# A change to a kernel

A Trainium2 kernel in raw Bass. Each change is traced through the code before it is run; then its result is given, and at the end why.

## The inputs

From the reference program:

~~~python
D_MODEL = 2048
BATCH = 1
SEQ = 256
DEPTH = 1
GRID_W = 64
CTX_LEN = 256
HEAD_DIM = 128
NA_HEADS = 8
RET_HEADS = 8
NA_WIDTH = NA_HEADS * HEAD_DIM
RET_WIDTH = RET_HEADS * HEAD_DIM
MIX_WIDTH = NA_WIDTH + RET_WIDTH
WIN_ROWS = 8
WIN_COLS = 16
RET_CHUNK = 128
ROPE_BASE = 10000.0
N_EXPERTS = 16
EXPERT_FF = 1024
CAPACITY_FACTOR = 2
N_MOD = 6
EPS = 1e-6
NEG_INF = -1e30
KV_COLS = 2 * NA_WIDTH + 2 * RET_WIDTH
IN_COLS = KV_COLS + NA_WIDTH + 2 * RET_WIDTH
LAT_SPLITS = (NA_WIDTH, 2 * NA_WIDTH, 2 * NA_WIDTH + RET_WIDTH, KV_COLS, KV_COLS + NA_WIDTH, KV_COLS + NA_WIDTH + RET_WIDTH)
CTX_KV_SPLITS = (NA_WIDTH, 2 * NA_WIDTH, 2 * NA_WIDTH + RET_WIDTH)
CTX_Q_SPLITS = (NA_WIDTH, NA_WIDTH + RET_WIDTH)
kernel_name = 'hybrid_natten_retention_ecmoe_dit_block'
_drawn_inputs = setup_inputs
def setup_inputs(seed: int = 0) -> dict:
    key = jax.random.key(seed)
    ks = jax.random.split(key, 24)
    f32 = jnp.float32
    def nrm(k, shape, scale):
        return jax.random.normal(k, shape, f32) * scale
    gamma0 = 1.0 - 2.0 ** (-5.0 - jnp.arange(RET_HEADS, dtype=f32))
    decay_logit = jnp.log(gamma0) - jnp.log1p(-gamma0)
    return {
        'x': nrm(ks[0], (BATCH, SEQ, D_MODEL), 1.0),
        'c': nrm(ks[1], (BATCH, D_MODEL), 1.0),
        'ctx': nrm(ks[2], (BATCH, CTX_LEN, D_MODEL), 1.0),
        'c_ctx': nrm(ks[3], (D_MODEL,), 1.0),
        'w_mod': nrm(ks[4], (DEPTH, D_MODEL, N_MOD * D_MODEL), 0.5 * D_MODEL ** -0.5),
        'b_mod': nrm(ks[5], (DEPTH, N_MOD * D_MODEL), 0.02),
        'norm_mix_w': 1.0 + nrm(ks[6], (DEPTH, D_MODEL), 0.02),
        'norm_ffn_w': 1.0 + nrm(ks[7], (DEPTH, D_MODEL), 0.02),
        'w_in': nrm(ks[8], (DEPTH, D_MODEL, IN_COLS), D_MODEL ** -0.5),
        'na_rpb': nrm(ks[9], (DEPTH, NA_HEADS, 2 * WIN_ROWS - 1, 2 * WIN_COLS - 1), 0.1),
        'ret_decay_fwd': decay_logit[None] + nrm(ks[10], (DEPTH, RET_HEADS), 0.1),
        'ret_decay_bwd': decay_logit[None] + nrm(ks[11], (DEPTH, RET_HEADS), 0.1),
        'ret_gn_w': 1.0 + nrm(ks[12], (DEPTH, RET_WIDTH), 0.02),
        'w_out': nrm(ks[13], (DEPTH, MIX_WIDTH, D_MODEL), MIX_WIDTH ** -0.5),
        'w_router': nrm(ks[14], (DEPTH, D_MODEL, N_EXPERTS), D_MODEL ** -0.5),
        'w_gate': nrm(ks[15], (DEPTH, N_EXPERTS, D_MODEL, EXPERT_FF), D_MODEL ** -0.5),
        'w_up': nrm(ks[16], (DEPTH, N_EXPERTS, D_MODEL, EXPERT_FF), D_MODEL ** -0.5),
        'w_down': nrm(ks[17], (DEPTH, N_EXPERTS, EXPERT_FF, D_MODEL), EXPERT_FF ** -0.5),
        'final_norm_w': 1.0 + nrm(ks[18], (D_MODEL,), 0.02),
    }
def setup_inputs(seed=0):
    import zlib
    import numpy as np
    out = dict(_drawn_inputs(seed))
    spreads = {}
    factors = {'b_mod': 3.121,
     'norm_mix_w': 8.0,
     'norm_ffn_w': 8.0,
     'na_rpb': 25.631,
     'ret_gn_w': 8.0,
     'final_norm_w': 8.061}
    for name, (base, spread) in spreads.items():
        noise = np.random.default_rng([zlib.crc32(name.encode()), seed]).standard_normal(out[name].shape)
        drawn = base * np.exp(spread * noise) if base else spread * noise
        out[name] = __import__('jax').numpy.asarray(drawn.astype(out[name].dtype))
    for name, factor in factors.items():
        out[name] = (out[name] * factor).astype(out[name].dtype)
    return out
~~~

## The kernel

This version passes the check below. Parts that the changes do not touch are left out, as marked.

~~~python
from contextlib import ExitStack
import concourse.bass as bass
import numpy as np
from concourse import mybir
F32 = mybir.dt.float32
F32R = mybir.dt.float32r
BF16 = mybir.dt.bfloat16
ALU = mybir.AluOpType
ACT = mybir.ActivationFunctionType
AX_X = mybir.AxisListType.X
P = 128
D = 2048
KC = D // P
SEQ = 256
# ... lines 15 to 19 left out
E = 16
FF = 1024
CAP = 32
FC = FF // P
COL = {"kn": 0, "vn": 1024, "kr": 2048, "vr": 3072, "qn": 4096, "qr": 5120, "gr": 6144}
BLOCKS = [(kind, g) for fam in (("kn", "qn", "vn"), ("kr", "qr", "vr", "gr")) for g in range(2) for kind in fam]
NB = len(BLOCKS)
NO = D // 512
MOD_BEFORE = 8
# ... lines 29 to 84 left out
def host_constants():
# ... lines 86 to 90 left out
    ident = np.eye(P)
# ... lines 92 to 100 left out
    stack = np.tile(np.eye(CAP), (4, 1))
# ... lines 102 to 105 left out
    spread = np.concatenate([np.tile(ident[:, 32 * e:32 * e + 32], (1, 4)) for e in range(4)], 1)
# ... lines 107 to 118 left out
def build(nc, x, x_cols, cond, w_mod_a, w_mod_b, b_row, w_in, rpb, w_out,
# ... lines 120 to 123 left out
    ring = at("ring", 0, [8, 2048])
# ... lines 125 to 140 left out
    h2n = at("h2n", 112, [2, D])
# ... lines 142 to 144 left out
    gup = at("gup", 144, [4, 512])
    sgate = at("sgate", 152, [FC, CAP])
    hT = at("hT", 153, [FC, CAP])
# ... lines 148 to 152 left out
    yy = at("yy", 160, [4, 512])
    spare = at("spare", 160, [4096])
    tmp = at("tmp", 172, [4, 512])
    tg = at("tg", 176, [SEQ])
    oha = at("oha", 177, [2, P])
    pb = at("pb", 180, [2, 512])
    gcur = at("gcur", 180, [SEQ])
    spread = at("spread", 181, [4, P])
# ... lines 161 to 168 left out
    fwb = at("fwb", 190, [D])
# ... lines 170 to 178 left out
    ones = more("ones", [P])
# ... lines 180 to 186 left out
    ss = more("ss", [8])
    rs = more("rs", [8])
# ... lines 189 to 196 left out
    ident = small[:, 0:128]
# ... lines 198 to 200 left out
    stack = small[:, 672:704]
# ... lines 202 to 221 left out
    bank = [es.enter_context(nc.psum_tensor(f"bank{i}", [P, 512], F32)) for i in range(8)]
    def sem(name):
        return es.enter_context(nc.semaphore(name))
# ... lines 225 to 235 left out
    out_done = sem("out_done")
# ... lines 237 to 259 left out
    shift_in, shift_pe = sem("shift_in"), sem("shift_pe")
    r_pe, r_dve, r_act = sem("r_pe"), sem("r_dve"), sem("r_act")
    lg_pe, lg_copied = sem("lg_pe"), sem("lg_copied")
    og_ok, og_pe, tg_ok = sem("og_ok"), sem("og_pe"), sem("tg_ok")
    down_begun = sem("down_begun")
    moe_used, gathered, xg_dve = sem("moe_used"), sem("gathered"), sem("xg_dve")
# ... lines 266 to 271 stand in the diff
    item_at = {it: n for n, it in enumerate(items)}
    slot, fill, fills, free_at = [], [], [0] * 12, [-99] * 12
    for n, item in enumerate(items):
        kind, b, q = item
        usable = [0, 1, 2, 3]
        if n < item_at["w", PAIRED, 0]:
# ... lines 278 to 297 left out
    before = {}
# ... lines 299 to 323 left out
    def slot_buf(s):
        return ring[:, s, :] if s < 8 else (ring_b if s < 10 else ring_c)[:, s % 2, :]
    def moe_item(g, ei, i):
        first = isinstance(g, int) and g == ei == 0
        if first and i == RING:
            return spare[:, :], spare_full, 16
        n = i if first and i < RING else i - 1
        d = moe_pairs[n % RING]
        return pair_buf(d), ring_full[2 * d], g * (16 * 8) + (fills[2 * d] + 16 * (2 * ei + n // RING + 1))
# ... lines 333 to 338 stand in the diff
    out_v = out[0].rearrange("(t p) d -> t p d", p=P)
    block = es.enter_context(nc.Block())
    @block.sync
    def _(sp):
        for j in range(4):
            sp.dma_start(xnT[:, 4 * j:4 * j + 4, :].rearrange("p k t -> p (k t)"), x_cols[j]).then_inc(tok_in[j], 16)
        for n, (kind, b, q) in enumerate(items):
            if fill[n] > 16:
                k0, b0, q0 = items[max(i for i in range(n) if slot[i] == slot[n])]
                if k0 == "mod" and b0 < MOD_BEFORE:
                    sp.wait_ge(mod_item_used, 4 * b0 + q0 + 1)
                elif k0 == "mod":
                    sp.wait_ge(mod_mac, KC * (b0 - MOD_BEFORE) + 2 * q0 + 2)
                else:
                    sp.wait_ge(lo_split, place(b0, 4 * q0 + 3) + 1)
            if kind == "mod" and b < MOD_BEFORE:
                src = w_mod_a[b, q]
            elif kind == "mod":
                src = w_mod_b[b - MOD_BEFORE, q]
            else:
                src = w_in[b, q] if b < NB else w_out[b - NB, q]
            sp.dma_start(slot_buf(slot[n]), src).then_inc(ring_full[slot[n]], 16)
        def expert_item(e, i, at_):
            d = moe_pairs[at_ % RING]
            src = (w_gate, w_up, w_down)[i // 4][bass.ds(e, 1), i % 4]
            sp.dma_start(pair_buf(d), src.rearrange("a p n -> (a p) n")).then_inc(ring_full[2 * d], 16)
        def last_down_item(j):
            s = 2 * moe_pairs[(7 + j // 2) % RING] + j % 2
            sp.dma_start(slot_buf(s), w_down_last[j]).then_inc(ring_full[s], 16)
        for i in range(RING):
            d = moe_pairs[i]
            if i == 0:
                sp.wait_ge(ret_out, 8)
                sp.wait_ge(ret_gated, 2)
            if d < 2:
                for s in (2 * d, 2 * d + 1):
                    _, b0, q0 = items[max(n for n in range(n_items) if slot[n] == s)]
                    sp.wait_ge(lo_split, place(b0, 4 * q0 + 3) + 1)
            if d == 4:
                sp.wait_ge(chunk_used, CHUNKS * (NB + NO))
            if d == 5:
                sp.wait_ge(r_pe, 1)
            expert_item(0, i, i)
        sp.wait_ge(h_sq, 2 * NO)
        sp.dma_start(spare[:, :], w_up[0, RING - 4]).then_inc(spare_full, 16)
        for n in range(RING + 1, 13):
            sp.wait_ge(moe_used, n - RING)
            expert_item(n // 12, n % 12, n - 1)
        with sp.Fori(0, E - 2) as e:
            for n in range(13, 25):
                sp.wait_ge(moe_used, e * 12 + (n - RING + 1))
                if n in (16, 20):
                    sp.sem_inc(down_begun, 1)
                expert_item(e + n // 12, n % 12, n - 1)
        for i in range(1, 8):
            sp.wait_ge(moe_used, 12 * (E - 1) + i - RING + 1)
            expert_item(E - 1, i, i - 1)
        for j in range(8):
# ... lines 397 to 410 stand in the diff
        def mod_item(i, q):
            if i >= 2 and q == 0:
                pe.wait_ge(mod_add, i - 1)
            wait_item(pe, ("mod", i, q))
            w = slot_buf(slot[item_at["mod", i, q]]).rearrange("p (k c) -> p k c", k=4)
            for quad in range(4):
                last = mm(bank[6 + i % 2][32 * quad:32 * quad + 32, :], csT[:, 4 * q + quad, :],
                          w[:, quad, :], start=q == 0, stop=q == 3)
            last.then_inc(mod_item_used, 1)
        def mod_sums(i):
            if i < MOD_BEFORE:
# ... lines 422 to 424 left out
                for j in range(4):
                    last = mm(bank[6 + i % 2][:, 2 * j:2 * j + 2], part[:, i % 2, P * j:P * j + P], sel, start=True, stop=True)
            else:
# ... lines 428 to 430 left out
                for half in range(2):
                    if (i - 4) // 2 in (2, 5):
                        quad = 2 * (i % 2) + half
                        last = mm(bank[7][32 * quad:32 * quad + 1, :], ones[:, 0:1], acc[:, 512 * half:512 * half + 512], start=True, stop=True)
                    else:
                        for i2 in range(4 * half, 4 * half + 4):
                            last = mm(bank[7][:, 2 * i2:2 * i2 + 2], acc[:, ffn_dims(i2)], ones[:, 0:2], start=True, stop=True)
            last.then_inc(mod_small, 1)
        def project(b, k, tiles=None):
# ... lines 440 to 447 left out
            for t in range(tiles_of(b)) if tiles is None else tiles:
# ... lines 449 to 451 left out
                cols = slice(P * t, P * t + P)
                if is_direct(b):
                    n = SEQ if BLOCKS[b][0] == "qn" else 2 * SEQ
                    to = ps[:, query_cols(b, t)] if BLOCKS[b][0] == "qn" else ps
                    shared = b == 1
                    mm(to, wh[:, cols], hi[:, k, 0:n], start=k == 0 and not (shared and t >= 2), stop=False)
                    mm(to, wl[:, cols], hi[:, k, 0:n], start=False, stop=False)
                    last = mm(to, wh[:, cols], lo[:, k, 0:n], start=False, stop=k == KC - 1 and not (shared and t < 2))
                else:
                    mm(ps, hi[:, k, cols], wh, start=k == 0, stop=False)
                    mm(ps, hi[:, k, cols], wl, start=False, stop=False)
                    last = mm(ps, lo[:, k, cols], wh, start=False, stop=k == KC - 1)
# ... lines 464 to 478 left out
        def na_scores(g, u):
# ... lines 480 to 486 left out
            mm(bank[4 + u % 2][:, :], qT[:, hh, P * qt:P * qt + P], kT[:, hh, :], start=True, stop=True).then_inc(na_score, 1)
# ... lines 488 to 495 left out
        def na_values(g, u):
# ... lines 497 to 504 left out
            for kt in range(4):
                last = mm(bank[7][:, 0:SEQ], vv[:, kt, P * (u // 2):P * (u // 2) + P], pT[:, (u // 2) % 2, kt, :],
                          start=kt == 0, stop=kt == 3)
            last.then_inc(na_out, 1)
        def ret_scores(g, hh):
# ... lines 510 to 515 left out
            for kt in range(4):
                last = mm(bank[4 + kt // 2][:, SEQ * (kt % 2):SEQ * (kt % 2) + SEQ], kT[:, hh, P * kt:P * kt + P],
                          qT[:, hh, :], start=True, stop=True)
            last.then_inc(ret_score, 1)
        def ret_values(g, hh):
# ... lines 521 to 529 left out
            for it in range(2):
                for kt in range(4):
                    last = mm(bank[6 + hh % 2][:, P * it:P * it + P], pT[:, hh % 2, kt, P * it:P * it + P],
                              vv[:, kt, P * hh:P * hh + P], start=kt == 0, stop=kt == 3)
            last.then_inc(ret_out, 1)
        def ret_turn(g):
            pe.wait_ge(ret_gated, g + 1)
            pe.wait_ge(mod_add, sums_by(10 + 4 * g, 8))
            for hh in range(4):
                for it in range(2):
                    last = nc.tensor.transpose(bank[6 + hh // 2][:, SEQ * (hh % 2) + P * it:SEQ * (hh % 2) + P * it + P],
                                               pb[:, it, P * hh:P * hh + P], ident)
            last.then_inc(ret_turned, 1)
        def row_on_all(m, quad, dst):
            return mm(dst, ones[32 * quad:32 * quad + 1, :], mrow[32 * quad:32 * quad + 1, m, :], start=True, stop=True)
        def token_sums(j):
            pe.wait_ge(folded, j + 1)
            for t in range(4):
                last = mm(bank[5][:, t:t + 1], stat[:, j, P * t:P * t + P], ones[:, 0:1], start=j == t == 0, stop=j == 3 and t == 3)
            last.then_inc(token_sq, 1)
# ... lines 550 to 558 stand in the diff
            token_sums(j)
            keep_clock(5 if j < 3 else 1)
        pe.wait_ge(c_act, 2)
        mod_item(0, 0)
        mod_item(0, 1)
        pe.wait_ge(diag_ok, 1)
        mm(bank[4][:, :], ones[:, :], diag, start=True, stop=True).then_inc(rstd_pe, 1)
        mod_item(0, 2)
        mod_item(0, 3)
        keep_clock(2)
        mod_sums(0)
        keep_clock(10)
# ... lines 571 to 583 left out
        def turn_stream(cb):
# ... lines 585 to 587 left out
            for t in range(2):
                pe.wait_ge(h_ready, 2 * cb + (2 if cb == NO - 1 else t + 1))
                for i in range(4):
                    k = 4 * cb + i
                    bk = bank[(0 if cb == NO - 1 else 6) + i // 2]
                    last = nc.tensor.transpose(bk[:, SEQ * (i % 2) + P * t:SEQ * (i % 2) + P * t + P],
                                               h[:, t, ffn_dims(k)], ident)
            last.then_inc(h_turned, 1)
        def router_chunks(j):
# ... lines 597 to 601 left out
            for quad in range(4):
                last = mm(bank[4][32 * quad:32 * quad + 32, 0:SEQ], wr_pad[:, 4 * j + quad, :], hTT[:, 4 * j + quad, :],
                          start=j == 0, stop=j == NO - 1)
            return last
        for b in range(PAIRED, NB + NO):
            for k in range(KC):
# ... lines 608 to 641 left out
                if b == NB + 1 and k == 9:
                    pe.wait_ge(shift_in, 1)
                    pe.wait_ge(ht_act, 1)
                    mm(bank[6][:, 0:E], ones[:, :], shift_sum, start=True, stop=True).then_inc(shift_pe, 1)
# ... lines 646 to 659 left out
        for t in range(2):
            last = nc.tensor.transpose(bank[0][0:E, P * t:P * t + P], aff[:, t, :], ident)
# ... lines 662 to 664 left out
        for cb in range(4):
            row_on_all(1, cb, bank[m5_bank[cb]][:, :]).then_inc(row_bc, 1)
        pe.wait_ge(r_dve, 3)
        for i in range(2):
            for t in range(2):
                last = nc.tensor.transpose(bank[1][:, E * (2 * i + t):E * (2 * i + t) + E],
                                           affT[0:16, 1 + i, P * t:P * t + P], ident[0:16, 0:16])
# ... lines 672 to 674 left out
        for t in range(2):
            srcs = [(ones_b, eq_b[:, 0, :])] * (t == 1) + [(tri_b, eq_b[:, t, :]), (ones_b, gt_b[:, 0, :]), (ones_b, gt_b[:, 1, :])]
            for i, (l, r) in enumerate(srcs):
                last = mm(bank[4][:, E * t:E * t + E], l[:, :], r, start=i == 0, stop=i == len(srcs) - 1)
        last.then_inc(r_pe, 1)
        pe.wait_ge(r_dve, 5)
        for t in range(2):
            srcs = [(ones_b, sel_b[:, 0, :])] * (t == 1) + [(tri_b, sel_b[:, t, :])]
            for i, (l, r) in enumerate(srcs):
                last = mm(bank[5][:, E * t:E * t + E], l[:, :], r, start=i == 0, stop=i == len(srcs) - 1)
        last.then_inc(r_pe, 1)
        def gather(g, j):
            for k in range(2 * j, 2 * j + 2):
                for t in range(2):
                    last = mm(bank[2 + j % 2][:, P * (k % 2):P * (k % 2) + P], h2n[:, t, ffn_dims(k)],
                              oh[:, t, bass.ds(g * P, P)], start=t == 0, stop=t == 1)
            last.then_inc(gathered, 1)
        def combine(g, ei, cb):
            pe.wait_ge(y_ok, g * 16 + (4 * ei + cb + 2))
            pe.wait_ge(comb_add, g * 32 + (8 * ei + max(2 * cb - 2, 1)))
            for t in range(2):
                mm((bank[cb] if t else bank[6 + cb % 2])[:, :], gcur[:, P * t:P * t + P], yy[:, cb, :],
                   start=True, stop=True).then_inc(comb, 1)
# ... lines 698 to 700 left out
        pe.sem_inc(summed, 1)
        pe.sem_inc(comb, 1)
        def down_rows(g, ei):
            for j in range(4):
# ... lines 705 to 707 left out
                for r in (2 * j, 2 * j + 1):
                    for cb in range(4):
                        quad = (r + cb) % 4
                        last = mm(bank[cb][32 * quad:32 * quad + 32, :], hT[:, r, :], w[:, r % 2, 512 * cb:512 * cb + 512],
                                  start=r < 4, stop=r >= 4)
                last.then_inc(moe_used, 1)
            for cb in range(4):
# ... lines 715 to 735 stand in the diff
                for j in range(4):
                    if ei == 0 and m == 0:
                        if j == 0:
                            gather(g, 0)
                            gather(g, 1)
                        for n in (2 * j, 2 * j + 1):
# ... lines 742 to 745 left out
                    buf, full, count = moe_item(g, ei, i)
                    pe.wait_ge(full, count)
                    w = buf.rearrange("p (k c) -> p k c", k=4)
                    for half in range(2):
                        for kk in range(4):
                            last = mm(bank[2 * m + half][32 * kk:32 * kk + 32, :],
# ... lines 752 to 772 stand in the diff
        pe.wait_ge(comb_add, 1)
        for ei in range(4):
            expert(0, ei, down_rows)
        with pe.Fori(1, 3) as g:
            pe.wait_ge(comb_add, g * 32 + 1)
            for ei in range(4):
                expert(g, ei, down_rows)
        pe.wait_ge(comb_add, 3 * 32 + 1)
        for ei in range(4):
            expert(3, ei, down_columns if ei == 3 else down_rows)
    @block.scalar
    def _(act):
        a = nc.scalar.activation
        links = [0]
        def link(ins):
            links[0] += 1
            ins.then_inc(act_link, 1)
            act.wait_ge(act_link, links[0])
# ... lines 791 to 793 left out
        a(psumm[:, 0:1], mhalf[:, 0:1], ACT.Silu)
        for j in range(4):
            act.wait_ge(tok_in[j], 16)
            a(sq[:, j, :], xnT[:, 4 * j:4 * j + 4, :].rearrange("p k t -> p (k t)"), ACT.Square).then_inc(squares, 1)
            if j == 1:
                act.wait_ge(cond_in, 16)
                for i in range(2):
                    a(csT[:, :, i], cin[:, i, :], ACT.Silu).then_inc(c_act, 1)
        def decay_logs():
            act.wait_ge(lg_dve, 1)
            link(a(lg[:, 1, :], lg[:, 0, :], ACT.Exp, scale=-1.0))
            a(lg[:, 2, :], lg[:, 1, :], ACT.Ln, bias=1.0).then_inc(lg_act, 1)
        def mod_part(i):
# ... lines 807 to 809 left out
            a(part[:, i % 2, :], bank[6 + i % 2][:, :], ACT.Copy).then_inc(part_act, 1)
        def split(b, k):
# ... lines 812 to 817 left out
            a(whl[:, cidx % (AHEAD + 1), 0, :], slot_buf(slot[n])[:, 512 * (k % 4):512 * (k % 4) + 512], ACT.Copy).then_inc(hi_split, 1)
        def evacuate(b):
            kind = BLOCKS[b][0][0]
            for t in range(0, tiles_of(b), 2):
                wait_projected(act, b, t)
                if is_direct(b):
                    if b >= 3:
                        act.wait_ge(na_score, 8)
                    if kind == "k":
                        a(kT[:, t, :], bank[bank_of(b, t)][:, :], ACT.Copy).then_inc(ev_act, 1)
                    else:
                        a(qT[:, t, :], bank[bank_of(b, t)][:, query_cols(b, t)], ACT.Copy, scale=SCALE).then_inc(ev_act, 1)
# ... lines 830 to 847 left out
                a(dst, bank[bank_of(b, t)][:, :], ACT.Copy).then_inc(ev_act, 1)
        def query_tile(b, t):
            act.wait_ge(kq_turned, n_kq[b] + t + 1)
            src = bank[6 + (n_kq[b] + t) % 2][:, :].rearrange("p (h n) -> p h n", h=4)
            a(qT[:, :, P * t:P * t + P], src, ACT.Copy, scale=SCALE).then_inc(kq_act, 1)
        def na_exponent(g, u):
            n = 8 * g + u
            act.wait_ge(na_biased, n + 1)
            a(pb[:, u % 2, :], pb[:, u % 2, :], ACT.Exp, bias=nmax[:, n % 4:n % 4 + 1],
              accum_out=psumm[:, n % 4:n % 4 + 1]).then_inc(na_exp, 1)
        def na_keep(g, u):
            act.wait_ge(na_turned, 8 * g + u + 1)
            src = bank[6][:, :].rearrange("p (k n) -> p k n", k=4)
            a(pT[:, (u // 2) % 2, :, P * (u % 2):P * (u % 2) + P], src, ACT.Copy).then_inc(na_pt, 1)
        def na_mixed(g, u):
            hn = 4 * g + u // 2
            act.wait_ge(na_out, hn + 1)
            a(mixT[:, hn, :], bank[7][:, 0:SEQ], ACT.Copy).then_inc(na_mix, 1)
# ... lines 866 to 874 left out
        def ret_keep(g, hh):
# ... lines 876 to 879 left out
            src = bank[6 + hh % 2][:, 0:SEQ].rearrange("p (t e) -> p t e", t=2)
            a(pb[:, :, P * hh:P * hh + P], src, ACT.Copy).then_inc(ret_kept, 1)
        def ret_mixed(g, half):
            act.wait_ge(ret_turned, g + 1)
            hn = 8 + 4 * g + 2 * half
            a(mixT[:, hn, :], bank[6 + half][:, 0:SEQ], ACT.Copy, scale=gnc[:, hn - 8:hn - 7]).then_inc(ret_mix_a, 1)
        def ahead(cidx):
            b, k = step_at(cidx)
            split(b, k)
            if b == 0:
# ... lines 890 to 895 left out
                a(uh[:, k, :], xnT[:, k, :], ACT.Copy).then_inc(uh_ok, 1)
            if b == NB:
# ... lines 898 to 906 left out
                a(mh[:, k, :], mixT[:, k, :], ACT.Copy).then_inc(mh_ok, 1)
        def keep_stream(cb):
# ... lines 909 to 911 left out
            a(hTT[:, 4 * cb:4 * cb + 2, :], bank[0 if cb == NO - 1 else 6][:, :].rearrange("p (k n) -> p k n", k=2),
              ACT.Copy).then_inc(ht_act, 1)
# ... lines 914 to 928 left out
        for b in range(PAIRED, NB + NO):
            prev = b - 1
            for k in range(KC):
# ... lines 932 to 963 left out
                if prev in RET_BLOCKS and k == 2:
                    act.wait_ge(ev_dve, n_even[prev] + 1)
                    act.wait_ge(ev_act, n_even[prev] + 1)
                    a(gg[:, :, :], gg[:, :, :], ACT.Silu).then_inc(gate_act, 1)
# ... lines 968 to 971 left out
                if b == NB + 1 and k == 5:
                    act.wait_ge(ret_turned, 2)
                    act.dma_start(spread[:, :, :], k_late[:, 0:512].rearrange("p (e m) -> p e m", e=4)).then_inc(late_in, 16)
                    act.dma_start(tri[:, :], k_late[:, 512:640]).then_inc(late_in, 16)
                if b >= NB and k == 9:
# ... lines 977 to 980 left out
                    a(part[:, cb % 2, :], bank[4 + cb % 2][:, :], ACT.Copy).then_inc(row_act, 1)
                if b > NB and k == 5:
                    keep_stream(b - NB - 1)
                if b > NB and k in (3, 4):
                    cb, t = b - 1 - NB, k - 3
                    act.wait_ge(h_ready, 2 * cb + t + 1)
                    a(tmp[:, t, :], h[:, t, 512 * cb:512 * cb + 512], ACT.Square,
                      accum_out=ss[:, 4 * t + cb:4 * t + cb + 1]).then_inc(h_sq, 1)
        for t in range(2):
            act.wait_ge(h_ready, 2 * NO - 1 + t)
            a(tmp[:, t, :], h[:, t, 1536:2048], ACT.Square, accum_out=ss[:, 4 * t + 3:4 * t + 4]).then_inc(h_sq, 1)
# ... lines 992 to 995 left out
        act.wait_ge(rstd_ok, 2)
        for t in range(2):
            a(h2n[:, t, :], h[:, t, :], ACT.Copy, scale=rs[:, t:t + 1]).then_inc(h2_act, 1)
        act.wait_ge(chunk_used, CHUNKS * (NB + NO))
        for cb in range(4):
            act.wait_ge(row_bc, NO + cb + 1)
# ... lines 1002 to 1029 stand in the diff
        links = [0]
        def link(ins):
            links[0] += 1
            ins.then_inc(dve_link, 1)
            dve.wait_ge(dve_link, links[0])
        for j in range(4):
            dve.wait_ge(squares, j + 1)
            link(v.tensor_tensor(sq[:, j, 0:1024], sq[:, j, 0:1024], sq[:, j, 1024:2048], ALU.add))
            v.tensor_tensor(stat[:, j, :], sq[:, j, 0:512], sq[:, j, 512:1024], ALU.add).then_inc(folded, 1)
        dve.wait_ge(token_sq, 4)
        v.tensor_scalar(rs[:, 4:8], bank[5][:, 0:4], 1.0 / D, EPS, ALU.mult, ALU.add).then_inc(mean_sq, 1)
        dve.wait_ge(consts_in, 16)
        dve.wait_ge(rstd_ok, 1)
        for t in range(4):
            last = v.tensor_scalar(diag[:, P * t:P * t + P], ident, rs[:, t:t + 1], None, ALU.mult)
# ... lines 1045 to 1048 left out
        def normalize(k):
            v.tensor_tensor(xnT[:, k, :], xnT[:, k, :], rstd_b, ALU.mult).then_inc(normed, 1)
        def decay_logs(last):
            if last:
                dve.wait_ge(lg_act, 1)
                link(v.tensor_scalar(lg[:, 0, :], decs, 0.0, None, ALU.min))
                v.tensor_tensor(lg[:, 3, :], lg[:, 0, :], lg[:, 2, :], ALU.subtract).then_inc(lg_dve, 1)
            else:
                link(v.tensor_scalar(lg[:, 3, :], decs, -1.0, None, ALU.mult))
                v.tensor_tensor(lg[:, 0, :], lg[:, 3, :], decs, ALU.max).then_inc(lg_dve, 1)
        def mod_finish(i):
# ... lines 1060 to 1067 left out
            elif m in (2, 5):
                if i == MOD_BEFORE:
                    dve.wait_ge(rows_in, 32)
                for half in range(2):
                    r = 32 * (2 * (i % 2) + half)
# ... lines 1073 to 1079 left out
        def mod_multiply(i, k):
# ... lines 1081 to 1089 left out
            else:
                dve.wait_ge(mod_mac, KC * (i - MOD_BEFORE) + k)
                ins = v.scalar_tensor_tensor(out=acc, in0=w, scalar=csT[:, k, 0:1], in1=acc, op0=ALU.mult, op1=ALU.add)
# ... lines 1093 to 1107 left out
        def evacuate(b):
            kind = BLOCKS[b][0][0]
            for t in range(1, tiles_of(b), 2):
                wait_projected(dve, b, t)
                if is_direct(b):
# ... lines 1113 to 1116 left out
                    else:
                        v.tensor_scalar(qT[:, t, :], bank[bank_of(b, t)][:, query_cols(b, t)], SCALE, None, ALU.mult).then_inc(ev_dve, 1)
# ... lines 1119 to 1134 left out
        def key_tile(b, t):
            dve.wait_ge(kq_turned, n_kq[b] + t + 1)
            src = bank[6 + (n_kq[b] + t) % 2][:, :].rearrange("p (h n) -> p h n", h=4)
            v.tensor_copy(kT[:, :, P * t:P * t + P], src).then_inc(kq_dve, 1)
        def na_bias(g, u):
# ... lines 1140 to 1151 left out
            v.tensor_scalar(nmax[:, n % 4:n % 4 + 1], prec[:, n % 4:n % 4 + 1], -1.0, None, ALU.mult).then_inc(na_biased, 1)
        def na_normal(g, u):
# ... lines 1154 to 1156 left out
            v.tensor_scalar(pb[:, u % 2, :], pb[:, u % 2, :], prec[:, n % 4:n % 4 + 1], None, ALU.mult).then_inc(na_norm, 1)
# ... lines 1158 to 1188 left out
        def ret_gate(g):
            dve.wait_ge(gate_act, g + 1)
            v.tensor_tensor(pb[:, :, :], pb[:, :, :], gg[:, :, :], ALU.mult).then_inc(ret_gated, 1)
        def ret_mixed(g, half):
            dve.wait_ge(ret_turned, g + 1)
            dve.wait_ge(ret_mix_a, 2 * g + half + 1)
            hn = 9 + 4 * g + 2 * half
            v.tensor_scalar(mixT[:, hn, :], bank[6 + half][:, SEQ:512], gnc[:, hn - 8:hn - 7], None, ALU.mult).then_inc(ret_mix_d, 1)
# ... lines 1197 to 1206 left out
        def keep_stream(cb):
            dve.wait_ge(h_turned, cb + 1)
            src = bank[1 if cb == NO - 1 else 7][:, :].rearrange("p (k n) -> p k n", k=2)
            v.tensor_copy(hTT[:, 4 * cb + 2:4 * cb + 4, :], src).then_inc(ht_dve, 1)
# ... lines 1211 to 1220 left out
        def ahead(cidx):
            b, k = step_at(cidx)
            if b == 0:
                dve.wait_ge(normed, k + 1)
                v.tensor_scalar(xnT[:, k, 0:SEQ], xnT[:, k, 0:SEQ], acol[:, 0, k:k + 1], modc[:, 0, k, 0:1],
                                ALU.mult, ALU.add).then_inc(u_aff, 1)
# ... lines 1227 to 1301 left out
        v.tensor_scalar(rs[:, 4:6], rs[:, 2:4], 1.0 / D, EPS, ALU.mult, ALU.add).then_inc(mean_sq, 1)
        keep_stream(NO - 1)
        dve.wait_ge(lg_pe, 1)
        v.tensor_copy(lpart[:, :], bank[4][:, 0:SEQ]).then_inc(lg_copied, 1)
# ... lines 1306 to 1314 left out
        v.tensor_tensor(aff[:, :, :], aff[:, :, :], rmax.unsqueeze(2).broadcast_to([P, 2, E]),
                        ALU.subtract).then_inc(r_dve, 1)
        dve.wait_ge(r_act, 1)
        link(v.tensor_reduce(rsum, aff[:, :, :], AX_X, ALU.add))
        link(v.reciprocal(rmax, rsum))
        v.tensor_tensor(aff[:, :, :], aff[:, :, :], rmax.unsqueeze(2).broadcast_to([P, 2, E]), ALU.mult).then_inc(r_dve, 1)
        dve.wait_ge(r_pe, 2)
        link(v.tensor_copy(affT[0:E, 0, :], bank[0][0:E, 0:SEQ]))
        for i in range(4):
            left = affT[0:E, 3 if i else 0, :]
            link(v.max(top8[0:E, 8 * i:8 * i + 8], left))
            if i < 3:
                link(v.match_replace(affT[0:E, 3, :], top8[0:E, 8 * i:8 * i + 8], left, -1.0))
        v.tensor_scalar(affT[0:E, 1, :], affT[0:E, 0, :], top8[0:E, 31:32], None, ALU.is_gt)
        v.tensor_scalar(affT[0:E, 2, :], affT[0:E, 0, :], top8[0:E, 31:32], None, ALU.is_equal).then_inc(r_dve, 1)
        dve.wait_ge(r_pe, 3)
        gts_ps = bank[1][:, 0:4 * E].rearrange("p (i t e) -> p i t e", i=2, t=2)
# ... lines 1332 to 1337 left out
        ps_t = bank[4][:, 0:2 * E].rearrange("p (t e) -> p t e", t=2)
        link(v.tensor_scalar(sels, ps_t, float(CAP), None, ALU.is_le))
        link(v.tensor_tensor(sels, sels, slotm, ALU.mult))
        link(v.tensor_tensor(sels, sels, gts, ALU.add))
        v.tensor_copy(sel_b, sels).then_inc(r_dve, 1)
        dve.wait_ge(r_pe, 5)
        ps_s = bank[5][:, 0:2 * E].rearrange("p (t e) -> p t e", t=2)
        link(v.tensor_tensor(slotm, ps_s, sels, ALU.mult))
        def one_hot(e0, n):
            for t in range(2):
                last = v.tensor_tensor(oh[:, t, CAP * e0:CAP * (e0 + n)].rearrange("p (e s) -> p e s", e=n),
                                       slotm[:, t, e0:e0 + n].unsqueeze(2).broadcast_to([P, n, CAP]),
                                       slots.unsqueeze(1).broadcast_to([P, n, CAP]), ALU.is_equal)
            last.then_inc(r_dve, 1)
        one_hot(0, 4)
        for credit in (y_ok, g_ok, hid_ok, comb_add):
            dve.sem_inc(credit, 1)
        one_hot(4, 12)
        def weighted(cb):
            v.tensor_tensor(yy[:, cb, :], bank[cb][:, :], m5[:, 512 * cb:512 * cb + 512], ALU.mult).then_inc(y_ok, 1)
        def scattered(g, ei, cb):
            for t in range(2):
                dve.wait_ge(comb, g * 32 + (8 * ei + 2 * cb + t + 2))
                hs = h[:, t, 512 * cb:512 * cb + 512]
                ps = bank[cb] if t else bank[6 + cb % 2]
                v.tensor_tensor(hs, hs, ps[:, :], ALU.add).then_inc(comb_add, 1)
        def down_rows(g, ei):
            dve.wait_ge(moe_used, g * 48 + (12 * ei + 12))
            for cb in range(4):
                weighted(cb)
# ... lines 1368 to 1379 stand in the diff
                for k in (2 * j, 2 * j + 1):
                    last = v.tensor_scalar(xg[:, k, :], bank[2 + j % 2][:, P * (k % 2):P * (k % 2) + P], a2[:, k:k + 1],
                                           modc[:, 2, k, 0:1], ALU.mult, ALU.add)
                last.then_inc(xg_dve, 1)
            for t in range(2):
                last = v.tensor_tensor(oha[:, t, :].rearrange("p (e s) -> p e s", e=4),
                                       oh[:, t, bass.ds(g * P, P)].rearrange("p (e s) -> p e s", e=4),
# ... lines 1387 to 1400 stand in the diff
            down(g, ei)
        with dve.Fori(0, 3) as g:
            tokens_of(g)
            for ei in range(4):
                expert(g, ei, down_rows)
# ... lines 1406 to 1424 stand in the diff
        links = [0]
        def link(ins):
            links[0] += 1
            ins.then_inc(pool_link, 1)
            pool.wait_ge(pool_link, links[0])
        gp.memset(csT[:, :, :], 0.0).then_inc(pool_init, 1)
        gp.memset(ones[:, :], 1.0).then_inc(pool_init, 1)
# ... lines 1432 to 1434 left out
        gp.tensor_tensor(rs[:, 0:4], rs[:, 4:8], mhalf[:, 0:4], ALU.pow).then_inc(rstd_ok, 1)
        def rope(b, t):
# ... lines 1437 to 1439 left out
            tv = tmp[:, t, :].rearrange("p (h a f e) -> p h a f e", h=4, a=2, f=2)
            rv = ropet[:, :].rearrange("p (h a f e) -> p h a f e", h=4, a=2, f=2)
            sv = sinT[:, t, :].rearrange("p (a f e) -> p a f e", a=2, f=2)
            for f in range(2):
                swapped = gp.tensor_tensor(rv[:, :, :, f], tv[:, :, :, 1 - f],
                                           sv[:, :, f].unsqueeze(1).broadcast_to([P, 4, 2, 32]), ALU.mult)
            link(swapped)
            link(gp.tensor_tensor(tmp[:, t, :].rearrange("p (h d) -> p h d", h=4),
                                  tmp[:, t, :].rearrange("p (h d) -> p h d", h=4),
                                  cosT[:, t, :].unsqueeze(1).broadcast_to([P, 4, P]), ALU.mult))
            gp.tensor_tensor(tmp[:, t, :], tmp[:, t, :], ropet[:, :], ALU.add).then_inc(roped, 1)
        def mask(n):
# ... lines 1452 to 1459 left out
            link(gp.tensor_tensor(wmask[:, n % 2, 1, :], gfb[:, 0, 256:640], gfb[:, 1, 0:384], ALU.add))
            gp.tensor_tensor(gfb[:, 0, 0:384], gfb[:, 0, 0:384], decay[:, 1280:1664], ALU.mult)
            link(gp.tensor_tensor(gfb[:, 1, 256:640], gfb[:, 1, 256:640], decay[:, 1664:2048], ALU.mult))
# ... lines 1463 to 1475 left out
        gp.tensor_tensor(rs[:, 0:2], rs[:, 4:6], mhalf[:, 0:2], ALU.pow).then_inc(rstd_ok, 1)
        pool.wait_ge(fw_in, 16)
        pool.wait_ge(gathered, 32)
        for i in range(6):
            cb, t = i // 2, i % 2
            pool.wait_ge(comb_add, E * 8 - 8 + i + 2)
            cs = slice(512 * cb, 512 * cb + 512)
            gp.tensor_tensor(h2n[:, t, cs], h[:, t, cs], fwb[:, cs], ALU.mult).then_inc(f_pre, 1)
        pool.wait_ge(f_mean, 1)
        gp.tensor_tensor(rs[:, 0:2], rs[:, 4:6], mhalf[:, 0:2], ALU.pow).then_inc(f_rstd, 1)
    es.close()
def kernel(**inputs):
# ... lines 1488 to 1492 left out
    def tiles(a, lead):
        n, rows, width = a.shape
        a = a.reshape(n, rows // P, P, width).transpose(0, 2, 1, 3)
        return np.ascontiguousarray(a).reshape(*lead, P, 2048)
    def wide_items(w):
        w = np.asarray(w)[0]
        return w.reshape(E, 4, -1, P, w.shape[2]).transpose(0, 1, 3, 2, 4).reshape(E, 4, P, 4096)
    consts = host_constants()
    w_mod, w_in, w_out = (np.asarray(inputs[n])[0] for n in ("w_mod", "w_in", "w_out"))
    b_mod = np.asarray(inputs["b_mod"]).reshape(6, D)
    mine = lambda a, n: np.broadcast_to(np.asarray(a).reshape(1, n), (P, n))
    router = np.asarray(inputs["w_router"])[0].reshape(KC, P, E).transpose(1, 0, 2).reshape(P, KC * E)
    small = [consts["small"], cols(inputs["norm_mix_w"]), cols(inputs["norm_ffn_w"]), cols(inputs["ret_gn_w"]),
             cols(b_mod[0]), cols(b_mod[1]), cols(b_mod[3]), cols(b_mod[4]),
             mine(inputs["ret_decay_fwd"], 8), mine(inputs["ret_decay_bwd"], 8), router]
    last_down = np.asarray(inputs["w_down"])[0, E - 1]
    tokens = np.concatenate([np.asarray(inputs["x"])[0], np.asarray(inputs["ctx"])[0]], 0)
    arrays = {
        "x": inputs["x"], "x_cols": tokens.T.reshape(4, 4, P, 512).transpose(0, 2, 1, 3).reshape(4, P, 2048),
        "cond": np.concatenate([cols(inputs["c"]), cols(inputs["c_ctx"])], 1),
        "w_mod_a": tiles(np.stack([np.concatenate([w_mod[512 * q:512 * q + 512, D * m + 256 * i:D * m + 256 * i + 256] for m in range(2)], 1)
                                   for i in range(MOD_BEFORE) for q in range(4)]), (MOD_BEFORE, 4)),
        "w_mod_b": tiles(np.stack([w_mod[256 * q:256 * q + 256, 1024 * i:1024 * i + 1024]
                                   for i in range(4, 12) for q in range(8)]), (8, 8)),
        "b_row": np.ascontiguousarray(b_mod[[2, 5]].reshape(2, 4, 512)),
        "w_in": tiles(np.stack([w_in[512 * q:512 * q + 512, COL[kind] + 512 * g:COL[kind] + 512 * g + 512]
                                for kind, g in BLOCKS for q in range(4)]), (NB, 4)),
# ... lines 1520 to 1527 stand in the diff
    feeds, args = {}, []
    for name, a in arrays.items():
        a = np.ascontiguousarray(a)
        feeds[f"in_{name}"] = a
        args.append(nc.dram_tensor(f"in_{name}", a.shape, mybir.dt.from_np(a.dtype), kind="ExternalInput").ap())
    args.append(nc.dram_tensor("out_0", (1, SEQ, D), F32, kind="ExternalOutput").ap())
# ... lines 1534 to 1536 left out
~~~

## The check

Each version is built for the chip and then run in the instruction-level simulator with its race detector on. The run must end, and the outputs must be finite and agree with the reference within bounds. A version can fail by a data race, a semaphore race, a deadlock, NaN or inf, wrong values, a read of memory that it has not written, or a refusal by the build. The simulator fills memory that was never written with NaN and refuses most reads of bytes that still belong to an earlier tile. The race detector takes semaphore waits and drains, with what follows from them, as order. Queue order serves between TensorE's matmuls and transposes, except in the row-tile case below; on another engine it does not order a compute instruction's write after an earlier compute instruction's read, whatever the distance. It also counts as data races, when nothing orders them, two engines on one PSUM bank and 32-partition quadrant, reads included; two matmuls from different row tiles of one tiling mode into one bank and quadrant; and two Pool instructions in which different Q7 cores both read or both write the same 16 partitions, the cores being counted from each operand's start partition. A wait on an engine's compute instruction covers its earlier compute instructions. Most reads of SBUF or PSUM bytes last written under another tensor's name are refused, padding included.

## Change 1, to the kernel above

~~~diff
--- before.py
+++ after.py
@@ -266,6 +266,7 @@
     gu_act, gu_dve, summed, silu_ok, hid_ok = sem("gu_act"), sem("gu_dve"), sem("summed"), sem("silu_ok"), sem("hid_ok")
     g_pe, g_ok, y_ok, comb, comb_add = sem("g_pe"), sem("g_ok"), sem("y_ok"), sem("comb"), sem("comb_add")
     f_pre, f_out_a = sem("f_pre"), sem("f_out_a")
+    gate_sum = sem("gate_sum")
     f_sq_a, f_mean, f_rstd, f_out = sem("f_sq_a"), sem("f_mean"), sem("f_rstd"), sem("f_out")
     items = stream_items()
     n_items = len(items)
@@ -333,6 +334,8 @@
     def pair_buf(d):
         both = ring[:, 2 * d:2 * d + 2, :] if d < 4 else (ring_b if d == 4 else ring_c)[:, :, :]
         return both.rearrange("p s c -> p (s c)")
+    last_bank = (bank[7], bank[0])
+    OUT_PIECES = ((1, 0, 512), (1, 512, 1280), (1, 1280, D), (0, 1024, D))
     def mod_acc(i):
         return (tmp[:, 0:2, :] if i == ASIDE else part[:, :, :]).rearrange("p a n -> p (a n)")
     x_v = x[0].rearrange("(t p) d -> t p d", p=P)
@@ -397,14 +400,10 @@
             if j % 2 == 0:
                 sp.wait_ge(moe_used, 12 * (E - 1) + 8 + j // 2 - RING + 1)
             last_down_item(j)
-        for i, (t, half) in enumerate(((1, 0), (0, 0), (1, 1), (0, 1))):
-            cs = slice(1024 * half, 1024 * half + 1024)
-            if i == 1:
-                sp.wait_ge(f_out_a, 1)
-            else:
-                sp.wait_ge(f_out, max(i, 1))
-            sp.dma_start(out_v[t][:, cs], h2n[:, t, cs]).then_inc(out_done, 16)
-        sp.wait_ge(out_done, 64)
+        for i, (t, c0, c1) in enumerate(OUT_PIECES):
+            sp.wait_ge(f_out, i + 1)
+            sp.dma_start(out_v[t][:, c0:c1], h2n[:, t, c0:c1]).then_inc(out_done, 16)
+        sp.wait_ge(out_done, 16 * (len(OUT_PIECES) + 1))
     @block.tensor
     def _(pe):
         mm = nc.tensor.matmul
@@ -550,9 +549,9 @@
         def pair(k):
             for b in range(PAIRED):
                 project(b, k)
-        def keep_clock(n):
+        def keep_clock(n, b=3):
             for _ in range(n):
-                mm(bank[3][:, 0:P], ones[:, :], ones[:, :], start=True, stop=True)
+                mm(bank[b][:, 0:P], ones[:, :], ones[:, :], start=True, stop=True)
         pe.wait_ge(pool_init, 2)
         keep_clock(18)
         for j in range(4):
@@ -715,21 +714,33 @@
                 combine(g, ei, cb)
         def down_columns(g, ei):
             for j in range(8):
-                half, r = j // 4, j % 4
+                cb, r = j // 2, j % 2
                 s = 2 * moe_pairs[(7 + j // 2) % RING] + j % 2
                 pe.wait_ge(ring_full[s], 16 * 8 * g + fills[s] + 16 * (2 * ei + 2) if j % 2 == 0 else fills[s] + 16)
-                w = slot_buf(s).rearrange("p (k c) -> p k c", k=2)
-                for n in range(2):
-                    for kk in range(2):
-                        quad = 2 * ((r + n) % 2) + kk
-                        last = mm(bank[2 * half + n][32 * quad:32 * quad + 32, :], hT[:, 2 * r + kk, :],
-                                  w[:, kk, 512 * n:512 * n + 512], start=r < 2, stop=r >= 2)
+                w = slot_buf(s).rearrange("p (k c) -> p k c", k=4)
+                for kk in range(4):
+                    last = mm(bank[cb][32 * kk:32 * kk + 32, :], hT[:, 4 * r + kk, :], w[:, kk, :],
+                              start=r == 0, stop=r == 1)
                 last.then_inc(moe_used, 1)
-                if j in (5, 6):
-                    combine(g, ei, j - 5)
-            combine(g, ei, 2)
-            combine(g, ei, 3)
+                if r == 0 and cb:
+                    combine(g, ei, cb - 1)
+                if j == 6:
+                    pe.wait_ge(comb_add, g * 32 + (8 * ei + 4))
+                    for t in range(2):
+                        mm(last_bank[t][:, :], ident, h[:, t, 1536:D], start=True, stop=False)
+            pe.wait_ge(y_ok, g * 16 + (4 * ei + 5))
+            for t in range(2):
+                mm(last_bank[t][:, :], gcur[:, P * t:P * t + P], yy[:, 3, :], start=False, stop=True).then_inc(comb, 1)
+        def spread_gates(g, ei):
+            pe.wait_ge(g_ok, g * 4 + (ei + 1))
+            mm(bank[5][:, 0:SEQ], spread[:, ei, :], tg[:, :], start=True, stop=True).then_inc(g_pe, 1)
+        def sum_quads(first, end):
+            for i in range(first, end):
+                last = mm(bank[4][:, CAP * i:CAP * i + CAP], gup[:, i // 4, P * (i % 4):P * (i % 4) + P], stack,
+                          start=True, stop=True)
+            return last
         def expert(g, ei, down):
+            final = isinstance(g, int) and g == ei == 3
             if ei:
                 pe.wait_ge(comb_add, g * 32 + (8 * ei + 1))
             for m in range(2):
@@ -752,21 +763,27 @@
                                       xg[:, 4 * j + kk, CAP * ei:CAP * ei + CAP],
                                       w[:, kk, 512 * half:512 * half + 512], start=j == 0, stop=j == 3)
                     last.then_inc(moe_used, 1)
-            pe.wait_ge(g_ok, g * 4 + (ei + 1))
+                    if final and 1 <= i < 7:
+                        keep_clock(10 if i != 4 else 4, 7)
+                    if final and i == 4:
+                        spread_gates(g, ei)
+                        pe.wait_ge(gu_act, g * 8 + (2 * ei + 1))
+                        pe.wait_ge(gu_dve, g * 8 + (2 * ei + 1))
+                        pe.wait_ge(hid_ok, g * 4 + (ei + 1))
+                        sum_quads(0, 8).then_inc(gate_sum, 1)
             if ei == 0:
+                pe.wait_ge(g_ok, g * 4 + (ei + 1))
                 pe.wait_ge(og_ok, g + 1)
                 for t in range(2):
                     last = nc.tensor.transpose(bank[5][:, SEQ + P * t:SEQ + P * t + P], oha[:, t, :], ident)
                 last.then_inc(og_pe, 1)
                 pe.wait_ge(tg_ok, g + 1)
-            mm(bank[5][:, 0:SEQ], spread[:, ei, :], tg[:, :], start=True, stop=True).then_inc(g_pe, 1)
+            if not final:
+                spread_gates(g, ei)
             pe.wait_ge(gu_act, g * 8 + (2 * ei + 2))
             pe.wait_ge(gu_dve, g * 8 + (2 * ei + 2))
             pe.wait_ge(hid_ok, g * 4 + (ei + 1))
-            for i in range(16):
-                last = mm(bank[4][:, CAP * i:CAP * i + CAP], gup[:, i // 4, P * (i % 4):P * (i % 4) + P], stack,
-                          start=True, stop=True)
-            last.then_inc(summed, 1)
+            sum_quads(8 if final else 0, 16).then_inc(summed, 1)
             pe.wait_ge(hid_ok, g * 4 + (ei + 2))
             pe.wait_ge(g_ok, g * 4 + (ei + 2))
             down(g, ei)
@@ -1002,28 +1019,46 @@
             a(m5[:, 512 * cb:512 * cb + 512], bank[m5_bank[cb]][:, :], ACT.Copy).then_inc(row_act, 1)
         act.wait_ge(r_pe, 1)
         act.dma_start(fwb[:, :], fw.partition_broadcast(P)).then_inc(fw_in, 16)
-        with act.Fori(0, 4) as g:
+        def keep_half(g, ei, m):
+            act.wait_ge(moe_used, g * 48 + (12 * ei + 4 * m + 4))
+            if m == 0:
+                act.wait_ge(summed, g * 4 + (ei + 1))
+            a(gup[:, 2 * m, :], bank[2 * m][:, :], ACT.Copy).then_inc(gu_act, 1)
+        def gate_silu(g, ei):
+            act.wait_ge(hid_ok, g * 4 + (ei + 1))
+            a(sgate[:, :, :], bank[4][:, 0:SEQ].rearrange("p (f n) -> p f n", f=FC), ACT.Silu).then_inc(silu_ok, 1)
+        def group(g):
             act.wait_ge(og_pe, g + 1)
             a(tg[:, :], bank[5][:, SEQ:2 * SEQ], ACT.Copy).then_inc(tg_ok, 1)
             for ei in range(4):
-                for m in range(2):
-                    act.wait_ge(moe_used, g * 48 + (12 * ei + 4 * m + 4))
-                    if m == 0:
-                        act.wait_ge(summed, g * 4 + (ei + 1))
-                    a(gup[:, 2 * m, :], bank[2 * m][:, :], ACT.Copy).then_inc(gu_act, 1)
-                act.wait_ge(summed, g * 4 + (ei + 2))
-                act.wait_ge(hid_ok, g * 4 + (ei + 1))
-                a(sgate[:, :, :], bank[4][:, 0:SEQ].rearrange("p (f n) -> p f n", f=FC), ACT.Silu).then_inc(silu_ok, 1)
+                keep_half(g, ei, 0)
+                if isinstance(g, int) and g == ei == 3:
+                    act.wait_ge(gate_sum, 1)
+                    gate_silu(g, ei)
+                    keep_half(g, ei, 1)
+                else:
+                    keep_half(g, ei, 1)
+                    act.wait_ge(summed, g * 4 + (ei + 2))
+                    gate_silu(g, ei)
+        with act.Fori(0, 3) as g:
+            group(g)
+        group(3)
         for i in range(8):
             cb, t = i // 2, i % 2
-            act.wait_ge(comb_add, E * 8 - 8 + i + 2)
-            a(ring[:, 0, 512 * t:512 * t + 512], h[:, t, 512 * cb:512 * cb + 512], ACT.Square,
-              accum_out=ss[:, 4 * t + cb:4 * t + cb + 1]).then_inc(f_sq_a, 1)
+            if cb == 3:
+                act.wait_ge(comb, E * 8 - 8 + i + 2)
+                src = last_bank[t][:, :]
+            else:
+                act.wait_ge(comb_add, E * 8 - 8 + i + 2)
+                src = h[:, t, 512 * cb:512 * cb + 512]
+            a(tmp[:, t, :], src, ACT.Square, accum_out=ss[:, 4 * t + cb:4 * t + cb + 1]).then_inc(f_sq_a, 1)
             if i >= 1:
                 act.wait_ge(f_sq_a, i)
         act.wait_ge(f_pre, 6)
         act.wait_ge(f_rstd, 1)
         a(h2n[:, 0, 0:1024], h2n[:, 0, 0:1024], ACT.Copy, scale=rs[:, 0:1]).then_inc(f_out_a, 1)
+        act.wait_ge(f_out_a, 1)
+        act.dma_start(out_v[0][:, 0:1024], h2n[:, 0, 0:1024]).then_inc(out_done, 16)
     @block.vector
     def _(dve):
         v = nc.vector
@@ -1368,12 +1403,11 @@
             for cb in range(4):
                 scattered(g, ei, cb)
         def down_columns(g, ei):
-            for half in range(2):
-                dve.wait_ge(moe_used, g * 48 + (12 * ei + 4 * half + 12))
-                weighted(2 * half)
-                weighted(2 * half + 1)
-                scattered(g, ei, 2 * half)
-                scattered(g, ei, 2 * half + 1)
+            for cb in range(4):
+                dve.wait_ge(moe_used, g * 48 + (12 * ei + 2 * cb + 10))
+                weighted(cb)
+                if cb < 3:
+                    scattered(g, ei, cb)
         def tokens_of(g):
             for j in range(8):
                 dve.wait_ge(gathered, g * 8 + (j + 1))
@@ -1387,14 +1421,21 @@
                                        aff[:, t, bass.ds(g * 4, 4)].unsqueeze(2).broadcast_to([P, 4, CAP]), ALU.mult)
             last.then_inc(og_ok, 1)
         def expert(g, ei, down):
-            for m in range(2):
+            def keep_half(m):
                 dve.wait_ge(moe_used, g * 48 + (12 * ei + 4 * m + 4))
                 if m == 0:
                     dve.wait_ge(summed, g * 4 + (ei + 1))
                 v.tensor_copy(gup[:, 2 * m + 1, :], bank[2 * m + 1][:, :]).then_inc(gu_dve, 1)
+            final = isinstance(g, int) and g == ei == 3
+            keep_half(0)
+            if not final:
+                keep_half(1)
             dve.wait_ge(g_pe, g * 4 + (ei + 1))
             dve.wait_ge(comb, g * 32 + (8 * ei + 1))
             v.tensor_copy(gcur[:, :], bank[5][:, 0:SEQ]).then_inc(g_ok, 1)
+            if final:
+                keep_half(1)
+                dve.wait_ge(summed, g * 4 + (ei + 2))
             dve.wait_ge(silu_ok, g * 4 + (ei + 1))
             v.tensor_tensor(hT[:, :, :], sgate[:, :, :], bank[4][:, SEQ:512].rearrange("p (f n) -> p f n", f=FC),
                             ALU.mult).then_inc(hid_ok, 1)
@@ -1406,19 +1447,18 @@
         tokens_of(3)
         for ei in range(4):
             expert(3, ei, down_columns if ei == 3 else down_rows)
-        dve.wait_ge(comb_add, E * 8 + 1)
         dve.wait_ge(fw_in, 16)
         dve.wait_ge(gathered, 32)
-        for t in range(2):
-            link(v.tensor_tensor(h2n[:, t, 1536:2048], h[:, t, 1536:2048], fwb[:, 1536:2048], ALU.mult))
+        dve.wait_ge(f_sq_a, 7)
+        v.tensor_tensor(h2n[:, 0, 1536:D], last_bank[0][:, :], fwb[:, 1536:D], ALU.mult)
         dve.wait_ge(f_sq_a, 8)
         link(v.tensor_reduce(rs[:, 2:4], ss[:, :].rearrange("p (t c) -> p t c", t=2), AX_X, ALU.add))
         v.tensor_scalar(rs[:, 4:6], rs[:, 2:4], 1.0 / D, EPS, ALU.mult, ALU.add).then_inc(f_mean, 1)
+        link(v.tensor_tensor(h2n[:, 1, 1536:D], last_bank[1][:, :], fwb[:, 1536:D], ALU.mult))
         dve.wait_ge(f_pre, 6)
         dve.wait_ge(f_rstd, 1)
-        for t, half in ((1, 0), (1, 1), (0, 1)):
-            cs = slice(1024 * half, 1024 * half + 1024)
-            v.tensor_scalar(h2n[:, t, cs], h2n[:, t, cs], rs[:, t:t + 1], None, ALU.mult).then_inc(f_out, 1)
+        for t, c0, c1 in OUT_PIECES:
+            v.tensor_scalar(h2n[:, t, c0:c1], h2n[:, t, c0:c1], rs[:, t:t + 1], None, ALU.mult).then_inc(f_out, 1)
     @block.gpsimd
     def _(pool):
         gp = nc.gpsimd
@@ -1520,8 +1560,8 @@
         "rpb": window_bias(np.asarray(inputs["na_rpb"])[0]),
         "w_out": tiles(np.stack([w_out[512 * q:512 * q + 512, 512 * j:512 * j + 512] for j in range(NO) for q in range(4)]), (NO, 4)),
         "w_gate": wide_items(inputs["w_gate"]), "w_up": wide_items(inputs["w_up"]), "w_down": wide_items(inputs["w_down"]),
-        "w_down_last": tiles(np.stack([last_down[256 * r:256 * r + 256, 1024 * j:1024 * j + 1024]
-                                       for j in range(2) for r in range(4)]), (8,)), "fw": inputs["final_norm_w"],
+        "w_down_last": tiles(np.stack([last_down[512 * r:512 * r + 512, 512 * j:512 * j + 512]
+                                       for j in range(4) for r in range(2)]), (8,)), "fw": inputs["final_norm_w"],
         "k_decay": consts["decay"], "k_small": np.concatenate(small, 1), "k_late": consts["late"],
     }
     nc = bacc.Bacc("TRN2", target_bir_lowering=False, num_devices=1)
~~~

### Trace

1. The hunks, in diff order.
 - New semaphore `gate_sum`.
 - `last_bank = (bank[7], bank[0])` and four `OUT_PIECES`.
 - SP tail: four output DMAs gated by `f_out`; final wait `16 * 5 = 80` on `out_done`.
 - `keep_clock` takes a bank.
 - PE `down_columns`: order by 512-column block, plus an identity product of `h` into banks 7 and 0. New `spread_gates` (bank 5) and `sum_quads` (bank 4).
 - PE `expert`: in the final expert, fillers into bank 7, and gate sums made at i == 4.
 - ACT: `Fori(0, 3)` plus `group(3)`; early Silu in the final expert; squares go to `tmp` and read `last_bank`; ACT issues one output DMA.
 - DVE: `down_columns`, the order inside `expert`, and the tail.
 - Host: `w_down_last` repacked.

2. Weight layout. The host builds index 2j+r from rows 512r..512r+511 and columns 512j..512j+511; `tiles` gives [P, 4, 512] flattened to 2048. PE at step j uses `cb, r = j // 2, j % 2`, the same index, and `rearrange("p (k c) -> p k c", k=4)`. Chunk kk is rows 512r+128kk, which is `hT[:, 4 * r + kk, :]`. j=0 fills bank 0 with start, j=1 stops it; j=7 stops bank 3. The four kk outputs lie in four quadrants, so each start clears its own zero region (Trainium skill, PSUM page). The buffers and `ring_full` counts are unchanged and `moe_used` still rises 8 times.

3. Credits at g=3, ei=3. Before this expert: `moe_used` 180, `comb` 121, `comb_add` 121, `y_ok` 61, `g_ok` 16, `hid_ok` 16, `summed` 16, `gu_act` and `gu_dve` 30, `g_pe` 15. Those with a credit started at 1.

4. Do the fillers in bank 7 meet a DVE read? The expert opens with `pe.wait_ge(comb_add, g * 32 + (8 * ei + 1))` = 121, so every earlier scatter read is finished. Banks 2 and 3, whose groups are open at i = 4..6, are untouched by starts in banks 4, 5 and 7. Closed.

5. Early gates at i == 4. `spread_gates` waits `g_ok` 16: DVE has read bank 5 for the previous expert. ACT's read of bank 5's upper half was closed at ei=0 by `tg_ok`. PE then waits `gu_act` 31 and `gu_dve` 31, which are `keep_half` for m=0. Those need `moe_used` 184, already issued with items 0..3. `hid_ok` 16 frees bank 4. `sum_quads(0, 8)` reads `gup[:, 0]` and `gup[:, 1]` only, both written. No cycle.

6. Can PE write bank 4's upper half while ACT's Silu reads the lower? ACT order is `keep_half(g, ei, 0)`, wait `gate_sum`, `gate_silu`, `keep_half(g, ei, 1)`. PE waits `gu_act` 32 before `sum_quads(8, 16)`. That increment comes from the copy after the Silu, and a wait on it covers the Silu. Closed by `pe.wait_ge(gu_act, g * 8 + (2 * ei + 2))`.

7. DVE in the final expert: `keep_half(0)`; wait `g_pe` 16, supplied by PE at i == 4; wait `comb` 121; `gcur` copy, `g_ok` 17; `keep_half(1)` at `moe_used` 188, `gu_dve` 32. Then `dve.wait_ge(summed, g * 4 + (ei + 2))` = 17, which `silu_ok` alone no longer implies. `silu_ok` 16 covers ACT's bank 4 read. `hid_ok` 17 releases PE. No engine waits on a later act of its own.

8. Down steps. DVE `weighted(cb)` waits 180+10+2cb: 190, 192, 194, 196, the counts after j = 1, 3, 5, 7. PE combines block 0 after j=2, block 1 after j=4, block 2 after j=6, each gated by `y_ok` 62, 63, 64. Scatters wait `comb` 122..127. Combine 2 reuses bank 6 after `comb_add` 122, the read of block 0's t=0. Every released bank was read first.

9. Identity product. The wait is 96+28 = 124, three adds: block 0 both tiles, block 1 t=0. Bank 0 was read by add 2, bank 7 by add 3; both are free. `h[:, t, 1536:D]` was finished by the previous expert, and DVE now writes only blocks 0..2. Operands are fp32, K=128, 512 columns, one bank. j=7 starts nothing in banks 0 or 7, so the bits survive and `start=False` adds onto `h`. `yy[:, 3]` is ready at `y_ok` 65 = 1+64. `comb` ends at 129, `comb_add` at 127. Does anything still want `comb_add` 129? That DVE wait is removed; ACT and Pool reach at most 120+5+2 = 127.

10. ACT squares. i=6 waits `comb` 128 and reads bank 7 while PE may write bank 0: different banks. i=7 waits 129. DVE reads bank 7 after `f_sq_a` 7 and bank 0 after `f_sq_a` 8, so the two readers never share a bank. PE's writes reach DVE through ACT's waits. Reuse of `tmp[:, t, :]`: before i=2 the wait `f_sq_a` 1 has passed, before i=3 it is 2, and so on. Is `tmp` free? Its first two rows lie at 172..176 KiB, within `spare` (160..176) and past `yy` (to 168). `spare` was consumed in expert 0, long before `comb_add` 122. Nothing reads the squares back.

11. DVE tail. The first product into `h2n[:, 0, 1536:D]` carries no increment; is it ordered before the in-place scale? The next `link(...tensor_reduce...)` waits on a later DVE instruction and thereby covers it. The t=1 product is linked itself. `gathered` 32 closes PE's reads of `h2n`, and `fw_in` covers `fwb`. Each product has one PSUM input, which is legal. `f_pre` 6 covers Pool's blocks 0..2; `f_rstd` covers `rs`.

12. Output coverage. t=1: 0..512, 512..1280, 1280..2048. t=0: 1024..2048 by DVE, 0..1024 by ACT. ACT waits `f_out_a` 1 before its DMA. SP waits `f_out` 1..4. Five DMAs give 80, the full sum, so no partial count can satisfy the last wait; the Trainium skill's DMA page warns of intermediate values only.

13. Loops. In ACT's `Fori(0, 3)` `isinstance(g, int)` is false, so the ordinary order runs; `group(3)` takes ints. PE and DVE also call `expert(3, ...)` with ints, so all three agree on the final branch. For other experts PE's `g_ok` wait still precedes bank 5 writes. The definition of `i` in PE's loop falls in left-out lines, but `moe_item(g, ei, i)` already uses it as the item number.

14. Forecast: no fault follows. The riskiest new access is the start into banks 7 and 0 at j == 6, closed by `pe.wait_ge(comb_add, g * 32 + (8 * ei + 4))`; next is bank 4 shared by Silu and the second sums, closed by `gu_act` 32. The version should pass.

Verdict before the run: it passes the check (chance of passing: 90 in 100).

### Result

The version passed the check. It also gave the right result on a Trainium2 chip.

## Why change 1 passed

A near version failed with a data race:

~~~text
PsumBankConflict: PSUM bank conflict (core 0): Activation READ(bank7) and the earlier DVE READ(bank7) both use PSUM bank 7, partitions 0-31, and nothing orders them: the earlier instruction is DVE instruction #1146 and engine Activation is only synchronized with DVE instructions through #1145.
Prior Instruction I-10007 : DVE TensorTensor wait:S[comb]>=128 out=[dt.float32@h2n_66_set+1536:[[4096, 128], [1, 512]]] in=[dt.float32@bank7_set:[[512, 128], [1, 512]], dt.float32@fwb_94_set+1536:[[2048, 128], [1, 512]]] op=AluOpType.mult 
[cut]
~~~

From that version to this one:

~~~diff
--- before.py
+++ after.py
@@ -1450,11 +1450,10 @@
         dve.wait_ge(fw_in, 16)
         dve.wait_ge(gathered, 32)
-        for t in range(2):
-            dve.wait_ge(comb, E * 8 + t)
-            last = v.tensor_tensor(h2n[:, t, 1536:D], last_bank[t][:, :], fwb[:, 1536:D], ALU.mult)
-        link(last)
+        dve.wait_ge(f_sq_a, 7)
+        v.tensor_tensor(h2n[:, 0, 1536:D], last_bank[0][:, :], fwb[:, 1536:D], ALU.mult)
         dve.wait_ge(f_sq_a, 8)
         link(v.tensor_reduce(rs[:, 2:4], ss[:, :].rearrange("p (t c) -> p t c", t=2), AX_X, ALU.add))
         v.tensor_scalar(rs[:, 4:6], rs[:, 2:4], 1.0 / D, EPS, ALU.mult, ALU.add).then_inc(f_mean, 1)
+        link(v.tensor_tensor(h2n[:, 1, 1536:D], last_bank[1][:, :], fwb[:, 1536:D], ALU.mult))
         dve.wait_ge(f_pre, 6)
         dve.wait_ge(f_rstd, 1)
~~~

The place that could break most easily is the tail, where ACT and DVE both read the banks holding block 3. ACT's square reads `last_bank[0]`, bank 7, after `comb` 128 and `last_bank[1]`, bank 0, after `comb` 129. DVE multiplies the same banks by `fwb`.

The near version released DVE's product by `dve.wait_ge(comb, E * 8 + t)`, 128 for t=0, the same count that releases ACT. Its message names this pair: the Activation read of bank 7 and the DVE TensorTensor with `wait:S[comb]>=128`, with nothing ordering them. In this version `dve.wait_ge(f_sq_a, 7)` holds the first product until the seventh square, the bank 7 one. The second product stands after `dve.wait_ge(f_sq_a, 8)`, so bank 0 is free too. The near version's bank 0 pair had the same shape at 129; the message does not name it.

The deciding rule is in the message and in the Trainium skill's PSUM page: two engines on one bank and 32-partition quadrant collide, two reads included.

PE's starts into banks 7 and 0 are kept safe by the wait for `comb_add` 124, after the reads of adds 2 and 3.

The trace in hindsight. The forecast was right. Step 10 decided it: DVE reads bank 7 after `f_sq_a` 7 and bank 0 after 8, exactly what the near version lacked. Step 14 ranked the start at j == 6 as riskiest and did not rank this pair, though step 10 had closed it. The recount agrees: `comb` 121 + 6 + 2 = 129, `comb_add` 121 + 6 = 127, `y_ok` 65, `out_done` 16 × 5 = 80. Step 13 took the meaning of `i` from its use in `moe_item(g, ei, i)`, its definition being left out; the pass fits that reading. The pass also settles for the checker the doubts on `tmp` reuse and on bank 4 shared by the Silu and the second sums.

To carry over. When a change makes two engines read one PSUM bank and 32-partition quadrant directly after the same matmul, check that one read is ordered after the other's completion, since a shared wait on the matmul's semaphore orders neither and two unordered reads there collide.
